# A change to a kernel

A Trainium2 kernel in raw Bass. Each change is traced through the code before it is run; then its result is given, and at the end why.

## The inputs

From the reference program:

~~~python
D_MODEL = 2048
BATCH = 1
SEQ = 256
DEPTH = 2
N_MIXERS = 2
N_HEADS = 8
HEAD_DIM = 128
V_DIM = 2 * HEAD_DIM
ATTN_WIDTH = N_HEADS * V_DIM
DIFF_QKV_COLS = 2 * N_HEADS * HEAD_DIM * 2 + N_HEADS * V_DIM
SW_GROUPS = ((128, 1), (512, 4), (2048, 16))
N_SW_GROUPS = len(SW_GROUPS)
SW_STEPS = 128
SW_GROUP_COLS = 2 * N_HEADS * HEAD_DIM + N_HEADS * V_DIM
BLOCK = 128
NUM_BUCKETS = 32
MAX_DISTANCE = 2048
D_FF = 5632
CONV_WIDTH = 3
EPS = 1e-6
NEG = -1e30
N_DIFF_LAYERS = (DEPTH + 1) // 2
N_DIL_LAYERS = DEPTH // 2
kernel_name = "hybrid_diffattn_dilated_convffn"
_drawn_inputs = setup_inputs
def setup_inputs(seed: int = 0) -> dict:
    key = jax.random.key(seed)
    ks = jax.random.split(key, 20)
    f32 = jnp.float32
    nrm = lambda k, shape, s: jax.random.normal(k, shape, f32) * s
    gain = lambda k, shape: 1.0 + 0.02 * jax.random.normal(k, shape, f32)
    return {
        "x": jax.random.normal(ks[0], (BATCH, SEQ, D_MODEL), f32),
        "rel_bias": nrm(ks[1], (NUM_BUCKETS, N_HEADS), 0.2),
        "ln_mix": gain(ks[2], (DEPTH, D_MODEL)),
        "ln_ffn": gain(ks[3], (DEPTH, D_MODEL)),
        "a_w_qkv": nrm(ks[4], (N_DIFF_LAYERS, D_MODEL, DIFF_QKV_COLS), D_MODEL ** -0.5),
        "a_q_norm": gain(ks[5], (N_DIFF_LAYERS, HEAD_DIM)),
        "a_k_norm": gain(ks[6], (N_DIFF_LAYERS, HEAD_DIM)),
        "a_lambda": nrm(ks[7], (N_DIFF_LAYERS, 4, HEAD_DIM), 0.1),
        "a_subln": gain(ks[8], (N_DIFF_LAYERS, V_DIM)),
        "a_w_o": nrm(ks[9], (N_DIFF_LAYERS, ATTN_WIDTH, D_MODEL), ATTN_WIDTH ** -0.5),
        "b_w_qkv": nrm(ks[10], (N_DIL_LAYERS, D_MODEL, N_SW_GROUPS * SW_GROUP_COLS), D_MODEL ** -0.5),
        "b_q_norm": gain(ks[11], (N_DIL_LAYERS, N_SW_GROUPS, HEAD_DIM)),
        "b_k_norm": gain(ks[12], (N_DIL_LAYERS, N_SW_GROUPS, HEAD_DIM)),
        "b_w_o": nrm(ks[13], (N_DIL_LAYERS, ATTN_WIDTH, D_MODEL), ATTN_WIDTH ** -0.5),
        "f_w_up": nrm(ks[14], (DEPTH, D_MODEL, 2 * D_FF), D_MODEL ** -0.5),
        "f_conv_w": nrm(ks[15], (DEPTH, CONV_WIDTH, 2 * D_FF), CONV_WIDTH ** -0.5),
        "f_conv_b": nrm(ks[16], (DEPTH, 2 * D_FF), 0.02),
        "f_w_down": nrm(ks[17], (DEPTH, D_FF, D_MODEL), D_FF ** -0.5),
    }
def setup_inputs(seed=0):
    import zlib
    import numpy as np
    out = dict(_drawn_inputs(seed))
    spreads = {}
    factors = {'ln_ffn': 3.289,
     'a_q_norm': 3.63,
     'a_k_norm': 4.001,
     'a_subln': 3.91,
     'b_q_norm': 23.109,
     'b_k_norm': 25.391,
     'f_conv_b': 3.319}
    for name, (base, spread) in spreads.items():
        noise = np.random.default_rng([zlib.crc32(name.encode()), seed]).standard_normal(out[name].shape)
        drawn = base * np.exp(spread * noise) if base else spread * noise
        out[name] = jnp.asarray(drawn.astype(out[name].dtype))
    for name, factor in factors.items():
        out[name] = (out[name] * factor).astype(out[name].dtype)
    return out
~~~

## The kernel

This version passes the check below. Parts that the changes do not touch are left out, as marked.

~~~python
import math
from contextlib import ExitStack, contextmanager
import numpy as np
import concourse.bass as bass
from concourse import mybir
F32 = mybir.dt.float32
F32R = mybir.dt.float32r
I32 = mybir.dt.int32
ALU = mybir.AluOpType
ACT = mybir.ActivationFunctionType
AX = mybir.AxisListType
P = 128
SEQ, D = 256, 2048
M = SEQ // P
KB = D // P
H, HD, VD = 8, 128, 256
F = 5632
FB = F // P
EPS = 1e-6
SCALE = HD ** -0.5
BUCKETS, MAX_DISTANCE = 32, 2048
GROUPS = ((128, 1), (512, 4), (2048, 16))
G = len(GROUPS)
MASKED = -1e30
LAM_INIT = 0.8 - 0.6 * math.exp(-0.3 * 0)
W = 2048
SLOTS = 4
LEAD = 2
ENTRIES = (("std", 0), ("std", 1), ("std", 2), ("std", 3), ("one", 4), ("std", 5), ("sum", 4), ("one", 6), ("sum", 6),
           ("std", 7))
FAST = (4, 6)
BY_DMA = (2, 3)
A_HEAD, B_HEAD, OUT, UP, UP_BLOCKS, DOWN = 8, 12, 16, len(ENTRIES), FB // 4, FB
A0 = 0
AO0 = A0 + H * A_HEAD
UP0 = (AO0 + OUT, 0)
DN0 = (UP0[0] + UP * UP_BLOCKS, 0)
B0 = DN0[0] + DOWN
BO0 = B0 + H * B_HEAD
UP0 = (UP0[0], BO0 + OUT)
DN0 = (DN0[0], UP0[1] + UP * UP_BLOCKS)
END = DN0[1] + DOWN
assert all(x % SLOTS == 0 for x in (A_HEAD, 2 * B_HEAD, 2 * UP, DOWN))
def up_entry(c):
    for first, end in zip(UP0, DN0):
        if first <= c < end:
            return (c - first) % UP
    return None
def kind(c):
    e = up_entry(c)
    return "std" if e is None else ENTRIES[e][0]
def by_dma(c):
    return up_entry(c) in BY_DMA
def loads_of(c):
    if A0 <= c < AO0:
        return 2 if (c - A0) % A_HEAD < 4 else 1
    if B0 <= c < BO0:
        return 3
    if up_entry(c) is not None:
        return 0 if kind(c) == "sum" else 2
    return 1
def landed(c):
    return 16 * sum(loads_of(i) for i in range(c % SLOTS, c + 1, SLOTS))
def lows(c):
    return sum(not by_dma(i) for i in range(c + 1))
def dma_lows(c, e=None):
    return sum(by_dma(i) and e in (None, up_entry(i)) for i in range(c + 1))
def sums(c):
    return sum(kind(i) == "sum" for i in range(c + 1))
TURN = 2 * UP
TURN_LOWS, TURN_DMA, TURN_SUMS = lows(UP0[0] + TURN) - lows(UP0[0]), 2 * len(BY_DMA), 2 * len(FAST)
def turn_loads(c):
    return landed(c + TURN) - landed(c) if c + TURN < DN0[0 if c < DN0[0] else 1] else 0
A_RATE, B_RATE, RATE = 16 * 3 // A_HEAD, 16 * 9 // B_HEAD, 16 // SLOTS
G_MIX, G_FFN, G_AQ, G_AK, G_BQ, G_BK, G_SUB = 0, 32, 64, 65, 66, 69, 72
GAINS = 74
ROW = 384
KINDS = 1 + G
A_STEPS = (0, 2, 3, 6)
A_LAST_STEPS = (0, 2, 3, 5)
B_STEPS = (2, 4, 6, 8)
B_LAST_STEPS = (1, 2, 4, 5)
MAGIC = 0x5F3759DF
NEWTON = 3
RSQRT_STEPS = 3 + 3 * NEWTON
# ... lines 86 to 91 left out
def shape_tables():
    onehot = np.zeros((BUCKETS, ROW), np.float32)
    for i in range(ROW):
        onehot[bucket_of(SEQ - 1 - i), i] = 1.0
    dist = P + np.arange(P)[:, None] - np.arange(SEQ)[None, :]
    masks = np.zeros((P, KINDS, SEQ), np.float32)
    masks[:, 0][dist < 0] = MASKED
    for g, (_, dil) in enumerate(GROUPS):
        masks[:, 1 + g][(dist < 0) | (dist % dil != 0) | (dist > P * dil)] = MASKED
    return {"identity": np.eye(P, dtype=np.float32), "onehot": onehot, "masks": masks}
class Chain:
    def __init__(self, engine, sem):
        self.engine, self.sem, self.n, self.offset = engine, sem, 0, 0
    def step(self, instruction):
        instruction.then_inc(self.sem, 1)
        self.n += 1
    def settle(self):
        self.engine.wait_ge(self.sem, self.n + self.offset)
    @contextmanager
    def loop(self, turn, turns, steps):
        start, self.offset = self.n, turn * steps
        yield
        assert self.n - start == steps, (self.n - start, steps)
        self.n, self.offset = start + steps * turns, 0
def trunk(nc, x, rel_bias, ln_mix, ln_ffn, a_w_qkv, a_q_norm, a_k_norm, a_lambda, a_subln, a_w_o,
          b_w_qkv, b_q_norm, b_k_norm, b_w_o, f_w_up, f_conv_w, f_conv_b, f_w_down,
          identity, onehot, masks, out):
    bias_rows = nc.dram_tensor("bias_rows", (H, ROW), F32)
    bias_wide = nc.dram_tensor("bias_wide", (P, H, ROW), F32)
    with ExitStack() as ctx:
        def sb(name, shape, dt=F32):
            return ctx.enter_context(nc.sbuf_tensor(name, shape, dt))
        def sem(name):
            return ctx.enter_context(nc.semaphore(name))
# ... lines 126 to 137 left out
        psum = ctx.enter_context(nc.psum_tensor("psum", [P, 8, 512], F32))
        phase = sb("phase", [P, 14848])
        def part(at, *dims):
            n = int(np.prod(dims))
            assert at + n <= 14848
            v = phase[:, at:at + n]
            if len(dims) == 2:
                v = v.rearrange("p (a b) -> p a b", b=dims[1])
            if len(dims) == 3:
                v = v.rearrange("p (a b c) -> p a b c", b=dims[1], c=dims[2])
            return v
# ... lines 149 to 168 left out
        b_mask = part(9728, G, SEQ)
        b_row = part(10496, SEQ)
        b_oT = part(10752, KB, SEQ)
        hT = part(0, FB, SEQ)
        u = part(11264, 2 * M, 512)
        x_f32 = part(11264, 2 * len(FAST), SEQ)
        mix_f32 = part(12288, 4, len(FAST), P)
        c_gate = part(13312, 4, SEQ)
        t_onehot = part(5632, ROW)
        t_mask = part(6016, 1, SEQ)
        t_rows = part(6272, ROW)
        t_rel = part(6656, H)
        t_lam = part(11776, 4, HD)
# ... lines 182 to 206 left out
        lo_added = {e: sem(f"w_lo_added{e}") for e in BY_DMA}
# ... lines 208 to 225 left out
        (gate_u, val_u, gate_t, val_t, gate_init, val_init, gate_taps, val_taps, silu_ready, h_ready) = (
            sem(n) for n in ("gate_u", "val_u", "gate_t", "val_t", "gate_init", "val_init", "gate_taps", "val_taps",
                             "silu_ready", "h_ready"))
        down_quarter = sem("down_quarter")
        out_done = sem("out_done")
        block = ctx.enter_context(nc.Block())
        def at_least(engine, s, value):
            if not (isinstance(value, int) and value <= 0):
                engine.wait_ge(s, value)
        def xT_bank(n, k):
            if n == 0:
                return 4 + k // 2 % 4
            return k // 2 if n == 1 else k // 2 ^ 4
        def is_turn(turn, n):
            return isinstance(turn, int) and turn == n
        def b_bank(g, odd):
            return 4 + 2 * ((g + odd) % 2)
        def up_bank(layer, odd, tile=0):
            return 4 * ((odd + layer) % 2) + 2 * tile
        def down_bank(layer, q):
            return (2 * q + 4 * (1 - layer)) % 8
        def out_bank(n, half):
            return 4 * half if n == 1 else 4 - 4 * half
        def block_of(prev, b):
            return bass.ds(prev * 4 + b, 1)
        def tiles_of(ring, slot):
            return ring[:, slot, :].rearrange("p (i c) -> p i c", i=4)
        def raw_read(engine, c, turn=0):
            if by_dma(c):
                engine.wait_ge(lo_added[up_entry(c)], 16 * dma_lows(c, up_entry(c)) + turn * 32)
            else:
                at_least(engine, lo_ready, lows(c) + turn * TURN_LOWS)
        def lo_made(engine, c, turn=0):
            raw_read(engine, c, turn)
        def chunk_used(engine, c, more=0):
            engine.wait_ge(used, c + 1 + more)
        @block.sync
        def _(sp):
            def load_x(q):
                cols = slice(512 * q, 512 * (q + 1))
                src = x[0].rearrange("(m p) d -> p m d", p=P)[:, :, cols]
                sp.dma_start(resid[:, :, cols], src).then_inc(x_in[q], 16)
            def free_slot(c, more=0):
                at_least(sp, lo_ready, lows(c - SLOTS) + more)
            def load_a_head(c, h, more=0):
                for j in range(A_HEAD):
# ... lines 272 to 282 left out
                    else:
                        src = rows[:, 4096:6144].rearrange("(k p) c -> p k c", p=P)[:, :, bass.ts(h, 256)]
                        dst = w_raw[:, slot, 0:1024].rearrange("p (k c) -> p k c", k=4)
                        sp.dma_start(dst, src).then_inc(w_in[slot], 16)
            def load_b_head(c, h, more=0):
                for j in range(B_HEAD):
# ... lines 289 to 292 left out
                    for at, n, first in ((0, HD, 0), (HD, HD, 1024), (256, VD, 2048)):
                        src = rows[:, first:first + H * n].rearrange("(k p) c -> p k c", p=P)[:, :, bass.ts(h, n)]
                        sp.dma_start(dst[:, :, at:at + n], src).then_inc(w_in[slot], 16)
            def load_out(c, w):
                for j in range(OUT):
# ... lines 298 to 301 left out
                    dst = w_raw[:, slot, :].rearrange("p (k c) -> p k c", k=2)
                    sp.dma_start(dst, src).then_inc(w_in[slot], 16)
            def load_up_block(layer, c, t, turn=0):
                for e, (what, j) in enumerate(ENTRIES):
                    if what == "sum":
                        continue
                    slot = (c + e) % SLOTS
                    raw_read(sp, c + e - SLOTS, turn)
                    rows = f_w_up[layer, 256 * j:256 * (j + 1), :].rearrange("(k p) c -> p k c", p=P)
                    dst = tiles_of(w_raw, slot)
                    sp.dma_start(dst[:, 1:3, :], rows[:, :, 0:F][:, :, bass.ts(t, 512)]).then_inc(w_in[slot], 16)
                    sp.dma_start(dst[:, 0::3, :], rows[:, :, F:2 * F][:, :, bass.ts(t, 512)]).then_inc(w_in[slot], 16)
            def load_ffn(layer):
                c = UP0[layer]
                with sp.Fori(0, UP_BLOCKS // 2) as turn:
                    load_up_block(layer, c, turn * 2, turn)
                    load_up_block(layer, c + UP, turn * 2 + 1, turn)
                load_up_block(layer, c + UP * (UP_BLOCKS - 1), UP_BLOCKS - 1)
                c = DN0[layer]
                rows = f_w_down[layer].rearrange("(t j p) c -> p t j c", p=P, j=4)
                with sp.Fori(0, DOWN // 4) as t:
                    for j in range(4):
                        slot = (c + j) % SLOTS
                        free_slot(c + j, t * 4)
                        src = rows[:, bass.ts(t, 1), j, :].rearrange("p t c -> p (t c)")
                        sp.dma_start(w_raw[:, slot, :], src).then_inc(w_in[slot], 16)
            load_a_head(A0, 0)
            with sp.Fori(1, H) as h:
# ... lines 330 to 336 left out
            for q in range(4):
                sp.wait_ge(r_add, 12 + q + 1)
                sp.dma_start(out[0].rearrange("(m p) d -> p m d", p=P)[:, :, 512 * q:512 * (q + 1)],
                             resid[:, :, 512 * q:512 * (q + 1)]).then_inc(out_done, 16)
            sp.wait_ge(out_done, 64)
        @block.gpsimd
        def _(pool):
# ... lines 344 to 354 left out
            pool.dma_start(t_mask, masks[:, 0:1, :]).then_inc(mask_in, 16)
            def tables(first, heads):
                return bass.AP(bias_wide, first * ROW + P - 1, [[H * ROW - 1, P], [ROW, heads], [1, SEQ]])
            pool.wait_ge(bias_rows_made, 1)
# ... lines 359 to 381 left out
            def up(layer):
                for c in range(UP0[layer], DN0[layer]):
                    if by_dma(c):
                        pool.wait_ge(lo_negated, dma_lows(c))
                        pool.dma_start(w_lo[:, c % SLOTS, :], w_raw[:, c % SLOTS, :],
                                       accum_op=ALU.add).then_inc(lo_added[up_entry(c)], 16)
            up(0)
            pool.wait_ge(r_add, 8)
# ... lines 390 to 395 left out
        def _(act):
            def split(c, more=0, width=W, rate=RATE):
                if c >= END:
                    return
                slot = c % SLOTS
                act.wait_ge(w_in[slot], landed(c) + more * rate)
                at_least(act, used, c - SLOTS + 1 + more)
                nc.scalar.activation(w_hi[:, slot, 0:width], w_raw[:, slot, 0:width], ACT.Copy).then_inc(hi_ready, 1)
            def split_up(c, turn):
                slot = c % SLOTS
                if kind(c) == "sum":
                    act.wait_ge(sum_ready, sums(c) + turn * TURN_SUMS)
                else:
                    act.wait_ge(w_in[slot], landed(c) + turn * turn_loads(c))
                act.wait_ge(used, c - SLOTS + 1 + turn * TURN)
                cols = slice(512 if kind(c) == "one" else 0, W)
                nc.scalar.activation(w_hi[:, slot, cols], w_raw[:, slot, cols], ACT.Copy).then_inc(hi_ready, 1)
                if by_dma(c):
                    nc.scalar.activation(w_lo[:, slot, :], w_raw[:, slot, :], ACT.Copy, scale=-1.0).then_inc(lo_negated, 1)
            def a_width(j):
                return W if j % A_HEAD < 4 else W // 2
# ... lines 417 to 431 left out
            def begin(n, gain, j, before):
                if j == 0:
                    take_xT(n, gain, 2)
                    take_xT(n, gain, 3)
                if j < 2:
                    for q in range(max(before, 2 * j), 2 * j + 2):
                        if n > 0:
                            act.wait_ge(r_add, 4 * (n - 1) + q + 1)
                        squares(n, q)
# ... lines 441 to 534 left out
            def out_proj(c, n, gain, oT, oT_act, oT_dve, attend, steps):
                chunk_used(act, c - 1)
                for j in range(OUT):
# ... lines 538 to 549 left out
                    if j in (9, 11):
                        chunk_used(act, c + j)
                        take_xT(n, gain, (j - 9) // 2)
            def take_p1(c, turn, layer, odd, tg):
                chunk_used(act, c, turn * TURN)
                nc.scalar.activation(u[:, 0, :], psum[:, up_bank(layer, 1 - odd), :], ACT.Copy).then_inc(p1_out, 1)
            def scale_u(layer, tg):
                for i in range(2 * M):
                    act.wait_ge(u_summed, 4 * tg + i + 1)
                    ins = nc.scalar.activation(u[:, i, :], u[:, i, :], ACT.Copy, scale=r_r[:, i % M:i % M + 1])
                    if i % M == M - 1:
                        ins.then_inc((gate_u, val_u)[i // M], 1)
            def mix_high(layer):
                act.wait_ge(mix_ready, layer + 1)
                nc.scalar.activation(mixT[:, :, :, 0, :], mix_f32, ACT.Copy).then_inc(mix_hi, 1)
            def conv_init(layer, odd, tile, t, tg):
                act.wait_ge((gate_t, val_t)[tile], tg + 1)
                for b in range(4):
                    ch = bass.ds(t * 4 + (FB * tile + b), 1)
                    src = psum[:, up_bank(layer, odd, tile) + b // 2, SEQ * (b % 2):SEQ * (b % 2 + 1)]
                    dst = hT[:, block_of(t, b), :] if tile else c_gate[:, b:b + 1, :]
                    nc.scalar.activation(dst, src.rearrange("p (a b) -> p a b", a=1), ACT.Identity,
                                         scale=conv[:, layer, 2, ch],
                                         bias=conv[:, layer, 3, ch]).then_inc((gate_init, val_init)[tile], 1)
            def silu(tg):
                act.wait_ge(gate_taps, tg + 1)
                nc.scalar.activation(c_gate, c_gate, ACT.Silu).then_inc(silu_ready, 1)
            def up_block(layer, n, c, odd, t, tg, turn=0):
                first, last = is_turn(t, 0), is_turn(t, UP_BLOCKS - 1)
                if first:
                    split_up(c + 2, turn)
                    begin(n, G_FFN + KB * layer, 0, 2)
                    split_up(c + 3, turn)
                    begin(n, G_FFN + KB * layer, 1, 2)
                    mix_high(layer)
                    split_up(c + 4, turn)
                    act.wait_ge(r_rstd, 2 * layer + 2)
                else:
                    scale_u(layer, tg - 1)
                    split_up(c + 3, turn)
                    conv_init(layer, 1 - odd, 0, t - 1, tg - 1)
                    conv_init(layer, 1 - odd, 1, t - 1, tg - 1)
                    split_up(c + 4, turn)
                    silu(tg - 1)
                split_up(c + 5, turn)
                if last:
                    chunk_used(act, c + 1)
                    split_h(layer, 0)
                split_up(c + 6, turn)
                if last:
                    chunk_used(act, c + 3)
                    split_h(layer, 1)
                for e in range(7, UP + 1):
                    split_up(c + e, turn)
                take_p1(c + 7, turn, layer, odd, tg)
                split_up(c + UP + 1, turn)
                if not first:
                    act.wait_ge(h_ready, tg)
                split_up(c + UP + 2, turn)
            def split_h(layer, b, t=0):
                slot = 4 * b if b == 0 else 4 + 4 * ((b - 1) % 2)
                nc.scalar.activation(xT[:, slot:slot + 4, 0, :], hT[:, bass.ds(4 * b + 8 * t, 4), :],
                                     ACT.Copy).then_inc(xs_hi, 1)
            def down(layer, c, n):
                scale_u(layer, UP_BLOCKS * (layer + 1) - 1)
                split(c + 1 + LEAD)
                conv_init(layer, 0, 0, UP_BLOCKS - 1, UP_BLOCKS * (layer + 1) - 1)
                conv_init(layer, 0, 1, UP_BLOCKS - 1, UP_BLOCKS * (layer + 1) - 1)
                silu(UP_BLOCKS * (layer + 1) - 1)
                for j in range(2, 4):
                    split(c + j + LEAD)
                act.wait_ge(h_ready, UP_BLOCKS * (layer + 1))
                with act.Fori(0, 4) as t:
                    for j in range(8):
                        split(c + 4 + j + LEAD, t * 8)
                        if j == 1:
                            chunk_used(act, c + 3, t * 8)
                            split_h(layer, 2, t)
                        if j == 5:
                            chunk_used(act, c + 7, t * 8)
                            split_h(layer, 3, t)
                for j in range(8):
                    split(c + 36 + j + LEAD)
                    if j == 1:
                        chunk_used(act, c + 35)
                        split_h(layer, 10)
                if layer == 0:
                    take_xT(n, G_MIX + KB, 0)
                    take_xT(n, G_MIX + KB, 1)
            def ffn(layer, n):
                c = UP0[layer]
                g = UP_BLOCKS * layer
                up_block(layer, n, c, 0, 0, g)
                with act.Fori(0, UP_BLOCKS // 2 - 1) as t:
                    for i in (1, 2):
                        up_block(layer, n, c + i * UP, i % 2, t * 2 + i, t * 2 + (g + i), t)
                for i in (UP_BLOCKS - 2, UP_BLOCKS - 1):
                    up_block(layer, n, c + i * UP, i % 2, i, g + i)
                down(layer, DN0[layer], n + 1)
            def b_take(c, g, h, odd, more):
                chunk_used(act, c, more)
                at_least(act, b_tqk, h)
                at_least(act, b_vheld, h)
                if is_turn(h, 0) and g == 0:
                    act.wait_ge(r_rstd, 3)
                nc.scalar.activation(b_raw[:, 2 * g, :], psum[:, b_bank(g, odd), :], ACT.Copy,
                                     scale=r_r[:, 0:1]).then_inc(b_raw_act, 1)
# ... lines 657 to 660 left out
            def b_attend(j, h, steps):
                if j == 0:
                    b_squares(h)
                if j == steps[0]:
                    act.wait_ge(b_tqk, h + 1)
                    at_least(act, b_scores, h)
                    for g in range(G):
                        at = SEQ * (g % 2)
                        ins = nc.scalar.activation(b_qT[:, g, :], psum[:, g // 2, at:at + SEQ], ACT.Copy,
                                                   scale=gains[:, G_BQ + g:G_BQ + g + 1])
                    ins.then_inc(b_qT_ready, 1)
                if j == steps[1]:
                    act.wait_ge(b_nmx, h + 1)
                    nc.scalar.activation(b_lg[:, 0:768], b_lg[:, 0:768], ACT.Exp, bias=nmx[:, 1:2],
                                         accum_out=den[:, 1:2])
                    nc.scalar.activation(b_lg[:, 768:1152], b_lg[:, 768:1152], ACT.Exp, bias=nmx[:, 0:1],
                                         accum_out=den[:, 0:1]).then_inc(b_exp, 1)
                    act.wait_ge(b_rden, h + 1)
                    nc.scalar.activation(b_lg[:, 0:768], b_lg[:, 0:768], ACT.Copy, scale=rden[:, 1:2])
                    nc.scalar.activation(b_lg[:, 768:1152], b_lg[:, 768:1152], ACT.Copy,
                                         scale=rden[:, 0:1]).then_inc(b_probs, 1)
                if j == steps[2]:
                    act.wait_ge(b_tp, h + 1)
                    at_least(act, b_pv, h)
                    nc.scalar.activation(b_pT[:, 0:4, :], psum[:, 0, :].rearrange("p (a b) -> p a b", a=4),
                                         ACT.Copy).then_inc(b_pT_act, 1)
                if j == steps[3]:
                    act.wait_ge(b_pv, h + 1)
                    nc.scalar.activation(b_oT[:, bass.ds(2 * h, 1), :],
                                         psum[:, 3, 0:SEQ].rearrange("p (a b) -> p a b", a=1),
                                         ACT.Copy).then_inc(b_oT_act, 1)
# ... lines 692 to 727 left out
        def _(dve):
            chain = Chain(dve, dve_chain)
            def split(c, more=0, width=W):
                if c >= END:
                    return
                slot = c % SLOTS
                dve.wait_ge(hi_ready, c + 1 + more)
                nc.vector.tensor_tensor(w_lo[:, slot, 0:width], w_raw[:, slot, 0:width], w_hi[:, slot, 0:width],
                                        ALU.subtract).then_inc(lo_ready, 1)
            def split_up(c, turn):
                if by_dma(c):
                    return
                slot = c % SLOTS
                dve.wait_ge(hi_ready, c + 1 + turn * TURN)
                cols = slice(512 if kind(c) == "one" else 0, W)
                nc.vector.tensor_tensor(w_lo[:, slot, cols], w_raw[:, slot, cols], w_hi[:, slot, cols],
                                        ALU.subtract).then_inc(lo_ready, 1)
            def add_weights(c, to, turn):
                b, t = tiles_of(w_raw, c % SLOTS), tiles_of(w_raw, to % SLOTS)
                dve.wait_ge(w_in[c % SLOTS], landed(c) + turn * turn_loads(c))
                raw_read(dve, to - SLOTS, turn)
                chain.step(nc.vector.tensor_tensor(t[:, 0:2, :], b[:, 1::2, :], b[:, 0:1, :].to_broadcast([P, 2, 512]),
                                                   ALU.add))
                chain.settle()
                chain.step(nc.vector.tensor_tensor(t[:, 2, :], t[:, 0, :], b[:, 3, :], ALU.add))
                chain.settle()
                nc.vector.tensor_tensor(t[:, 3, :], t[:, 2, :], b[:, 2, :], ALU.add).then_inc(sum_ready, 1)
            def mix_x(n, layer):
                dve.wait_ge(xT_hi, KB * n + 2 * FAST[-1] + 2)
                x = x_f32.rearrange("p (i k) c -> p i k c", k=2)
                a11, a12, a21, a22 = (x[:, :, k, P * m:P * (m + 1)] for m in range(M) for k in range(2))
                s1, s2, s3, s4 = (mix_f32[:, i, :, :] for i in range(4))
                nc.vector.tensor_tensor(s3, a11, a21, ALU.subtract)
                chain.step(nc.vector.tensor_tensor(s1, a21, a22, ALU.subtract))
                chain.settle()
                chain.step(nc.vector.tensor_tensor(s2, s1, a11, ALU.subtract))
                chain.settle()
                nc.vector.tensor_tensor(s4, s2, a12, ALU.add).then_inc(mix_ready, 1)
            def mix_low(layer):
                dve.wait_ge(mix_hi, layer + 1)
                nc.vector.tensor_tensor(mixT[:, :, :, 1, :], mix_f32, mixT[:, :, :, 0, :], ALU.subtract).then_inc(mix_lo, 1)
            def combine(c, turn, layer, odd, tg):
                p1, p6, p7, p5 = (psum[:, up_bank(layer, 1 - odd) + i, :] for i in range(4))
                dve.wait_ge(p1_out, tg + 1)
                chunk_used(dve, c, turn * TURN)
                chain.step(nc.vector.tensor_tensor(u[:, 1, :], p6, u[:, 0, :], ALU.add))
                chain.settle()
                chain.step(nc.vector.tensor_tensor(u[:, 2, :], p5, u[:, 1, :], ALU.subtract))
                chain.settle()
                nc.vector.tensor_tensor(u[:, 1, :], p7, u[:, 1, :], ALU.add)
                nc.vector.tensor_tensor(u[:, 3, :], u[:, 2, :], p7, ALU.subtract).then_inc(combined, 1)
            def sum_u(c, turn, layer, odd, tg):
                chunk_used(dve, c, turn * TURN)
                dve.wait_ge(combined, tg + 1)
                for i in range(2 * M):
                    nc.vector.tensor_tensor(u[:, i, :], psum[:, up_bank(layer, odd) + i, :], u[:, i, :],
                                            ALU.add).then_inc(u_summed, 1)
            def a_width(j):
                return W if j % A_HEAD < 4 else W // 2
# ... lines 787 to 822 left out
            def begin(n, gain, j):
                if j == 0:
                    take_xT(n, gain, 2)
                    take_xT(n, gain, 3)
                if j == 1:
                    rstd(n)
# ... lines 829 to 953 left out
            def taps(layer, odd, tile, t, tg):
                def row(b, first):
                    return hT[:, block_of(t, b), first:SEQ] if tile else c_gate[:, b:b + 1, first:SEQ]
                def moved(b, by):
                    at = SEQ * (b % 2)
                    return psum[:, up_bank(layer, odd, tile) + b // 2, at:at + SEQ - by].rearrange("p (a b) -> p a b", a=1)
                for b in range(4):
                    ch = bass.ds(t * 4 + (FB * tile + b), 1)
                    dve.wait_ge((gate_init, val_init)[tile], 4 * tg + 2 * (b // 2) + 2)
                    chain.step(nc.vector.scalar_tensor_tensor(
                        out=row(b, 1), in0=moved(b, 1), scalar=conv[:, layer, 1, ch], in1=row(b, 1),
                        op0=ALU.mult, op1=ALU.add))
                chain.settle()
                for b in range(4):
                    ch = bass.ds(t * 4 + (FB * tile + b), 1)
                    ins = nc.vector.scalar_tensor_tensor(
                        out=row(b, 2), in0=moved(b, 2), scalar=conv[:, layer, 0, ch], in1=row(b, 2),
                        op0=ALU.mult, op1=ALU.add)
                ins.then_inc((gate_taps, val_taps)[tile], 1)
            def gated(t, tg):
                dve.wait_ge(val_taps, tg + 1)
                dve.wait_ge(silu_ready, tg + 1)
                h = hT[:, bass.ds(t * 4, 4), :]
                nc.vector.tensor_tensor(h, c_gate, h, ALU.mult).then_inc(h_ready, 1)
            def up_block(layer, n, c, odd, t, tg, turn=0):
                first, last = is_turn(t, 0), is_turn(t, UP_BLOCKS - 1)
                if first:
                    split_up(c + 2, turn)
                    begin(n, G_FFN + KB * layer, 0)
                    mix_x(n, layer)
                    split_up(c + 3, turn)
                    begin(n, G_FFN + KB * layer, 1)
                    mix_low(layer)
                    add_weights(c + 4, c + 6, turn)
                    split_up(c + 4, turn)
                else:
                    split_up(c + 3, turn)
                    add_weights(c + 4, c + 6, turn)
                    taps(layer, 1 - odd, 0, t - 1, tg - 1)
                    taps(layer, 1 - odd, 1, t - 1, tg - 1)
                    split_up(c + 4, turn)
                    gated(t - 1, tg - 1)
                split_up(c + 5, turn)
                add_weights(c + 7, c + 8, turn)
                if last:
                    split_h(layer, 0)
                split_up(c + 6, turn)
                if last:
                    split_h(layer, 1)
                for e in range(7, UP + 1):
                    split_up(c + e, turn)
                combine(c + 8, turn, layer, odd, tg)
                split_up(c + UP + 1, turn)
                split_up(c + UP + 2, turn)
                sum_u(c + UP - 1, turn, layer, odd, tg)
            def split_h(layer, b, t=0):
                slot = 4 * b if b == 0 else 4 + 4 * ((b - 1) % 2)
                dve.wait_ge(xs_hi, splits[0] + b + 1 + 2 * t)
                nc.vector.tensor_tensor(xT[:, slot:slot + 4, 1, :], hT[:, bass.ds(4 * b + 8 * t, 4), :],
                                        xT[:, slot:slot + 4, 0, :], ALU.subtract).then_inc(xs_lo, 1)
            def down(layer, c):
                split(c + 1 + LEAD)
                taps(layer, 0, 0, UP_BLOCKS - 1, UP_BLOCKS * (layer + 1) - 1)
                taps(layer, 0, 1, UP_BLOCKS - 1, UP_BLOCKS * (layer + 1) - 1)
                gated(UP_BLOCKS - 1, UP_BLOCKS * (layer + 1) - 1)
                for j in range(2, 4):
                    split(c + j + LEAD)
                with dve.Fori(0, 4) as t:
                    for j in range(8):
                        split(c + 4 + j + LEAD, t * 8)
                        if j == 1:
                            split_h(layer, 2, t)
                        if j == 5:
                            split_h(layer, 3, t)
                for j in range(8):
                    split(c + 36 + j + LEAD)
                    if j == 1:
                        split_h(layer, 10)
                splits[0] += DOWN // 4
                for q in range(4):
                    if q < 3:
                        dve.wait_ge(down_quarter, 3 * layer + q + 1)
                    else:
                        chunk_used(dve, c + DOWN - 1)
                    add_quarter(q, (down_bank(layer, q), down_bank(layer, q) + 1))
                    if q == 2 and layer == 0:
                        take_xT(2, G_MIX + KB, 0)
                if layer == 0:
                    take_xT(2, G_MIX + KB, 1)
            def ffn(layer, n):
                c = UP0[layer]
                g = UP_BLOCKS * layer
                up_block(layer, n, c, 0, 0, g)
                with dve.Fori(0, UP_BLOCKS // 2 - 1) as t, chain.loop(t, UP_BLOCKS // 2 - 1, 28):
                    for i in (1, 2):
                        up_block(layer, n, c + i * UP, i % 2, t * 2 + i, t * 2 + (g + i), t)
                for i in (UP_BLOCKS - 2, UP_BLOCKS - 1):
                    up_block(layer, n, c + i * UP, i % 2, i, g + i)
                down(layer, DN0[layer])
            def b_take(c, g, h, odd, more):
                chunk_used(dve, c, more)
                at_least(dve, b_tqk, h)
                at_least(dve, b_vheld, h)
                nc.vector.tensor_scalar(b_raw[:, 2 * g + 1, :], psum[:, b_bank(g, odd) + 1, :], r_r[:, 1:2], None,
                                        ALU.mult).then_inc(b_raw_dve, 1)
# ... lines 1059 to 1162 left out
        def _(pe):
            def part_of(ring, slot, at, n):
                return ring[:, slot, at:at + n]
# ... lines 1166 to 1178 left out
            def begin(n, j):
                if j == 0:
                    transpose_resid(n, 2)
                    transpose_resid(n, 3)
# ... lines 1183 to 1267 left out
            def out_proj(c, n, first_read, second_read, attend, steps):
# ... lines 1269 to 1272 left out
                for j in range(OUT):
# ... lines 1274 to 1280 left out
                    if j in (8, 9):
                        transpose_resid(n, j - 8)
            def product(x, m, c, tile, o, start=False, stop=False):
                xh, xl = (x[:, h, P * m:P * (m + 1)] for h in range(2))
                hi, lo = (part_of(ring, c % SLOTS, 512 * tile, 512) for ring in (w_hi, w_lo))
# ... lines 1286 to 1288 left out
            def up_entry_of(c, e, turn, own, other):
                what, j = ENTRIES[e]
                lo_made(pe, c, turn)
                if what == "std":
                    for i, tiles in enumerate(((1, 0), (2, 3))):
                        k = 2 * j + i
                        for half, tile in enumerate(tiles):
                            for m in range(M):
                                ins = product(xT[:, k, :, :], m, c, tile, psum[:, own + 2 * half + m, :],
                                              k == 0, k == KB - 1)
                    return ins.then_inc(used, 1)
                i = FAST.index(j)
                mix = [mixT[:, s, i, :, :] for s in range(4)]
                start, stop = i == 0, i == len(FAST) - 1
                if what == "one":
                    product(xT[:, 2 * j, :, :], 0, c, 1, psum[:, other, :], start, stop)
                    product(xT[:, 2 * j + 1, :, :], 0, c, 2, psum[:, own, :])
                    return product(mix[3], 0, c, 3, psum[:, own + 2, :]).then_inc(used, 1)
                product(mix[1], 0, c, 2, psum[:, other + 1, :], start, stop)
                product(mix[2], 0, c, 1, psum[:, other + 2, :], start, stop)
                product(mix[0], 0, c, 0, psum[:, other + 3, :], start, stop)
                return product(xT[:, 2 * j + 1, :, :], 1, c, 3, psum[:, own + 1, :]).then_inc(used, 1)
# ... lines 1311 to 1319 left out
            def up_block(layer, n, c, odd, t, tg, turn=0):
                first = is_turn(t, 0)
                if not first:
                    pe.wait_ge(combined, tg)
                for e, (what, j) in enumerate(ENTRIES):
                    if first:
                        pe.wait_ge(xT_lo, KB * n + 2 * j + 2)
                    if e == 4 and first:
                        pe.wait_ge(xT_lo, KB * (n + 1))
                        pe.wait_ge(mix_lo, layer + 1)
                    if e == 4 and not first:
                        pe.wait_ge(val_taps, tg)
                    up_entry_of(c + e, e, turn, up_bank(layer, odd), up_bank(layer, 1 - odd))
                    if first:
                        begin(n, e)
                    elif e == 0:
                        turn_u(layer, 1 - odd, tg - 1)
            def down_part(layer, c, more, slot_k, quarters, first=False, last=False):
                slot = c % SLOTS
                pe.wait_ge(lo_ready, lows(c) + more)
                for q in quarters:
                    hi, lo = part_of(w_hi, slot, 512 * q, 512), part_of(w_lo, slot, 512 * q, 512)
# ... lines 1342 to 1349 left out
                return ins
            def down_chunk(layer, c, more, slot_k, last=False):
                down_part(layer, c, more, slot_k, range(4), last=last).then_inc(used, 1)
            def down(layer, c):
                def block_ready(b, t=0):
                    pe.wait_ge(xs_lo, splits[0] + b + 1 + 2 * t)
                block_ready(0)
                pe.wait_ge(combined, UP_BLOCKS * (layer + 1))
                for j in range(4):
                    down_part(layer, c + j, 0, j, (0, 1), first=(j == 0))
                    if j == 0:
                        turn_u(layer, 0, UP_BLOCKS * (layer + 1) - 1)
                for j in range(4):
                    if j == 0:
                        pe.wait_ge(gate_taps, UP_BLOCKS * (layer + 1))
                        down_part(layer, c + j, 0, j, (2,), first=True)
                        pe.wait_ge(val_taps, UP_BLOCKS * (layer + 1))
                    down_part(layer, c + j, 0, j, (3,) if j == 0 else (2, 3), first=(j == 0)).then_inc(used, 1)
                with pe.Fori(0, 4) as t:
                    for j in range(8):
                        if j % 4 == 0:
                            block_ready(1 + j // 4, t)
                        down_chunk(layer, c + 4 + j, t * 8, 4 + j)
                for j in range(8):
                    if j % 4 == 0:
                        block_ready(9 + j // 4)
                    down_chunk(layer, c + 36 + j, 0, 4 + j, last=(j == 7))
                splits[0] += DOWN // 4
            def ffn(layer, n):
                c = UP0[layer]
                g = UP_BLOCKS * layer
                up_block(layer, n, c, 0, 0, g)
                with pe.Fori(0, UP_BLOCKS // 2 - 1) as t:
                    for i in (1, 2):
                        up_block(layer, n, c + i * UP, i % 2, t * 2 + i, t * 2 + (g + i), t)
                for i in (UP_BLOCKS - 2, UP_BLOCKS - 1):
                    up_block(layer, n, c + i * UP, i % 2, i, g + i)
                down(layer, DN0[layer])
            def b_attend(j, h, steps):
                if j == steps[0]:
                    pe.wait_ge(b_qkn, h + 1)
                    at_least(pe, b_oT_act, h)
                    at_least(pe, b_oT_dve, h)
                    for g in range(G):
# ... lines 1394 to 1481 left out
            ffn(1, 3)
INPUTS = ["x", "rel_bias", "ln_mix", "ln_ffn", "a_w_qkv", "a_q_norm", "a_k_norm", "a_lambda", "a_subln", "a_w_o",
          "b_w_qkv", "b_q_norm", "b_k_norm", "b_w_o", "f_w_up", "f_conv_w", "f_conv_b", "f_w_down"]
def kernel(**inputs):
    from concourse import bacc
    from concourse.bass_utils import run_bass_kernel_spmd
    nc = bacc.Bacc("TRN2", target_bir_lowering=False, num_devices=1, dynamic_dma_scratch_size=8192)
    arrays = {name: np.ascontiguousarray(inputs[name]) for name in INPUTS}
    arrays.update(shape_tables())
    given = {n: nc.dram_tensor(f"in_{n}", a.shape, mybir.dt.from_np(a.dtype), kind="ExternalInput").ap()
             for n, a in arrays.items()}
    out = nc.dram_tensor("out", (1, SEQ, D), F32, kind="ExternalOutput").ap()
    trunk(nc, **given, out=out)
    run = run_bass_kernel_spmd(nc, [{f"in_{n}": a for n, a in arrays.items()}], core_ids=[0])
    return run.results[0]["out"]
~~~

## The check

Each version is built for the chip and then run in the instruction-level simulator with its race detector on. The run must end, and the outputs must be finite and agree with the reference within bounds. A version can fail by a data race, a semaphore race, a deadlock, NaN or inf, wrong values, a read of memory that it has not written, or a refusal by the build. The simulator fills memory that was never written with NaN and refuses most reads of bytes that still belong to an earlier tile. The race detector takes semaphore waits and drains, with what follows from them, as order. Queue order serves between TensorE's matmuls and transposes, except in the row-tile case below; on another engine it does not order a compute instruction's write after an earlier compute instruction's read, whatever the distance. It also counts as data races, when nothing orders them, two engines on one PSUM bank and 32-partition quadrant, reads included; two matmuls from different row tiles of one tiling mode into one bank and quadrant; and two Pool instructions in which different Q7 cores both read or both write the same 16 partitions, the cores being counted from each operand's start partition. A wait on an engine's compute instruction covers its earlier compute instructions. Most reads of SBUF or PSUM bytes last written under another tensor's name are refused, padding included.

## Change 1, to the kernel above

~~~diff
--- before.py
+++ after.py
@@ -26,10 +26,11 @@
 W = 2048
 SLOTS = 4
 LEAD = 2
-ENTRIES = (("std", 0), ("std", 1), ("std", 2), ("std", 3), ("one", 4), ("std", 5), ("sum", 4), ("one", 6), ("sum", 6),
-           ("std", 7))
-FAST = (4, 6)
-BY_DMA = (2, 3)
+ENTRIES = (("std", 0), ("std", 1), ("std", 2), ("one", 4), ("std", 3), ("sum", 4), ("one", 5), ("sum", 5), ("one", 6),
+           ("sum", 6), ("std", 7))
+FAST = (4, 5, 6)
+ONES, SUMS = ([e for e, (what, j) in enumerate(ENTRIES) if what == k] for k in ("one", "sum"))
+BY_DMA = (1, 2)
 A_HEAD, B_HEAD, OUT, UP, UP_BLOCKS, DOWN = 8, 12, 16, len(ENTRIES), FB // 4, FB
 A0 = 0
 AO0 = A0 + H * A_HEAD
@@ -40,7 +41,7 @@
 UP0 = (UP0[0], BO0 + OUT)
 DN0 = (DN0[0], UP0[1] + UP * UP_BLOCKS)
 END = DN0[1] + DOWN
-assert all(x % SLOTS == 0 for x in (A_HEAD, 2 * B_HEAD, 2 * UP, DOWN))
+assert all(x % SLOTS == 0 for x in (A_HEAD, 2 * B_HEAD, 4 * UP, DOWN))
 def up_entry(c):
     for first, end in zip(UP0, DN0):
         if first <= c < end:
@@ -50,7 +51,7 @@
     e = up_entry(c)
     return "std" if e is None else ENTRIES[e][0]
 def by_dma(c):
-    return up_entry(c) in BY_DMA
+    return up_entry(c) in BY_DMA and all(not first <= c < first + UP for first in UP0)
 def loads_of(c):
     if A0 <= c < AO0:
         return 2 if (c - A0) % A_HEAD < 4 else 1
@@ -67,8 +68,9 @@
     return sum(by_dma(i) and e in (None, up_entry(i)) for i in range(c + 1))
 def sums(c):
     return sum(kind(i) == "sum" for i in range(c + 1))
-TURN = 2 * UP
-TURN_LOWS, TURN_DMA, TURN_SUMS = lows(UP0[0] + TURN) - lows(UP0[0]), 2 * len(BY_DMA), 2 * len(FAST)
+TURN_BLOCKS, BEFORE = 4, 2
+TURN = TURN_BLOCKS * UP
+TURN_LOWS, TURN_SUMS = lows(UP0[0] + BEFORE * UP + TURN) - lows(UP0[0] + BEFORE * UP), TURN_BLOCKS * len(FAST)
 def turn_loads(c):
     return landed(c + TURN) - landed(c) if c + TURN < DN0[0 if c < DN0[0] else 1] else 0
 A_RATE, B_RATE, RATE = 16 * 3 // A_HEAD, 16 * 9 // B_HEAD, 16 // SLOTS
@@ -172,7 +174,7 @@
         hT = part(0, FB, SEQ)
         u = part(11264, 2 * M, 512)
         x_f32 = part(11264, 2 * len(FAST), SEQ)
-        mix_f32 = part(12288, 4, len(FAST), P)
+        mix_f32 = part(12800, 4, len(FAST), P)
         c_gate = part(13312, 4, SEQ)
         t_onehot = part(5632, ROW)
         t_mask = part(6016, 1, SEQ)
@@ -252,7 +254,7 @@
             return ring[:, slot, :].rearrange("p (i c) -> p i c", i=4)
         def raw_read(engine, c, turn=0):
             if by_dma(c):
-                engine.wait_ge(lo_added[up_entry(c)], 16 * dma_lows(c, up_entry(c)) + turn * 32)
+                engine.wait_ge(lo_added[up_entry(c)], 16 * dma_lows(c, up_entry(c)) + turn * (16 * TURN_BLOCKS))
             else:
                 at_least(engine, lo_ready, lows(c) + turn * TURN_LOWS)
         def lo_made(engine, c, turn=0):
@@ -313,10 +315,12 @@
                     sp.dma_start(dst[:, 0::3, :], rows[:, :, F:2 * F][:, :, bass.ts(t, 512)]).then_inc(w_in[slot], 16)
             def load_ffn(layer):
                 c = UP0[layer]
-                with sp.Fori(0, UP_BLOCKS // 2) as turn:
-                    load_up_block(layer, c, turn * 2, turn)
-                    load_up_block(layer, c + UP, turn * 2 + 1, turn)
-                load_up_block(layer, c + UP * (UP_BLOCKS - 1), UP_BLOCKS - 1)
+                for i in range(BEFORE):
+                    load_up_block(layer, c + i * UP, i)
+                with sp.Fori(0, 2) as turn:
+                    for i in range(BEFORE, TURN_BLOCKS + BEFORE):
+                        load_up_block(layer, c + i * UP, turn * TURN_BLOCKS + i, turn)
+                load_up_block(layer, c + (UP_BLOCKS - 1) * UP, UP_BLOCKS - 1)
                 c = DN0[layer]
                 rows = f_w_down[layer].rearrange("(t j p) c -> p t j c", p=P, j=4)
                 with sp.Fori(0, DOWN // 4) as t:
@@ -580,31 +584,24 @@
                     split_up(c + 2, turn)
                     begin(n, G_FFN + KB * layer, 0, 2)
                     split_up(c + 3, turn)
+                    mix_high(layer)
                     begin(n, G_FFN + KB * layer, 1, 2)
-                    mix_high(layer)
-                    split_up(c + 4, turn)
                     act.wait_ge(r_rstd, 2 * layer + 2)
                 else:
+                    split_up(c + 3, turn)
                     scale_u(layer, tg - 1)
-                    split_up(c + 3, turn)
+                    if not is_turn(t, 1):
+                        act.wait_ge(h_ready, tg - 1)
                     conv_init(layer, 1 - odd, 0, t - 1, tg - 1)
                     conv_init(layer, 1 - odd, 1, t - 1, tg - 1)
-                    split_up(c + 4, turn)
                     silu(tg - 1)
-                split_up(c + 5, turn)
-                if last:
-                    chunk_used(act, c + 1)
-                    split_h(layer, 0)
-                split_up(c + 6, turn)
-                if last:
-                    chunk_used(act, c + 3)
-                    split_h(layer, 1)
-                for e in range(7, UP + 1):
+                for e in range(4, UP + 1):
                     split_up(c + e, turn)
-                take_p1(c + 7, turn, layer, odd, tg)
+                    if last and e in (5, 8):
+                        chunk_used(act, c + e - 4)
+                        split_h(layer, e // 6)
+                take_p1(c + ONES[-1], turn, layer, odd, tg)
                 split_up(c + UP + 1, turn)
-                if not first:
-                    act.wait_ge(h_ready, tg)
                 split_up(c + UP + 2, turn)
             def split_h(layer, b, t=0):
                 slot = 4 * b if b == 0 else 4 + 4 * ((b - 1) % 2)
@@ -613,6 +610,7 @@
             def down(layer, c, n):
                 scale_u(layer, UP_BLOCKS * (layer + 1) - 1)
                 split(c + 1 + LEAD)
+                act.wait_ge(h_ready, UP_BLOCKS * (layer + 1) - 1)
                 conv_init(layer, 0, 0, UP_BLOCKS - 1, UP_BLOCKS * (layer + 1) - 1)
                 conv_init(layer, 0, 1, UP_BLOCKS - 1, UP_BLOCKS * (layer + 1) - 1)
                 silu(UP_BLOCKS * (layer + 1) - 1)
@@ -639,12 +637,13 @@
             def ffn(layer, n):
                 c = UP0[layer]
                 g = UP_BLOCKS * layer
-                up_block(layer, n, c, 0, 0, g)
-                with act.Fori(0, UP_BLOCKS // 2 - 1) as t:
-                    for i in (1, 2):
-                        up_block(layer, n, c + i * UP, i % 2, t * 2 + i, t * 2 + (g + i), t)
-                for i in (UP_BLOCKS - 2, UP_BLOCKS - 1):
+                for i in range(BEFORE):
                     up_block(layer, n, c + i * UP, i % 2, i, g + i)
+                with act.Fori(0, 2) as t:
+                    for i in range(BEFORE, TURN_BLOCKS + BEFORE):
+                        up_block(layer, n, c + i * UP, i % 2, t * TURN_BLOCKS + i, t * TURN_BLOCKS + (g + i), t)
+                i = UP_BLOCKS - 1
+                up_block(layer, n, c + i * UP, i % 2, i, g + i)
                 down(layer, DN0[layer], n + 1)
             def b_take(c, g, h, odd, more):
                 chunk_used(act, c, more)
@@ -982,30 +981,29 @@
                     begin(n, G_FFN + KB * layer, 0)
                     mix_x(n, layer)
                     split_up(c + 3, turn)
+                    mix_low(layer)
                     begin(n, G_FFN + KB * layer, 1)
-                    mix_low(layer)
-                    add_weights(c + 4, c + 6, turn)
-                    split_up(c + 4, turn)
+                    add_weights(c + ONES[0], c + SUMS[0], turn)
                 else:
                     split_up(c + 3, turn)
-                    add_weights(c + 4, c + 6, turn)
+                    add_weights(c + ONES[0], c + SUMS[0], turn)
                     taps(layer, 1 - odd, 0, t - 1, tg - 1)
                     taps(layer, 1 - odd, 1, t - 1, tg - 1)
-                    split_up(c + 4, turn)
-                    gated(t - 1, tg - 1)
-                split_up(c + 5, turn)
-                add_weights(c + 7, c + 8, turn)
-                if last:
-                    split_h(layer, 0)
-                split_up(c + 6, turn)
-                if last:
-                    split_h(layer, 1)
-                for e in range(7, UP + 1):
+                for e in range(4, UP):
                     split_up(c + e, turn)
-                combine(c + 8, turn, layer, odd, tg)
+                    if e == 4:
+                        add_weights(c + ONES[1], c + SUMS[1], turn)
+                    if e == 7:
+                        add_weights(c + ONES[2], c + SUMS[2], turn)
+                    if last and e in (5, 8):
+                        split_h(layer, e // 6)
+                combine(c + SUMS[-1], turn, layer, odd, tg)
+                split_up(c + UP, turn)
                 split_up(c + UP + 1, turn)
                 split_up(c + UP + 2, turn)
                 sum_u(c + UP - 1, turn, layer, odd, tg)
+                if not first:
+                    gated(t - 1, tg - 1)
             def split_h(layer, b, t=0):
                 slot = 4 * b if b == 0 else 4 + 4 * ((b - 1) % 2)
                 dve.wait_ge(xs_hi, splits[0] + b + 1 + 2 * t)
@@ -1043,12 +1041,13 @@
             def ffn(layer, n):
                 c = UP0[layer]
                 g = UP_BLOCKS * layer
-                up_block(layer, n, c, 0, 0, g)
-                with dve.Fori(0, UP_BLOCKS // 2 - 1) as t, chain.loop(t, UP_BLOCKS // 2 - 1, 28):
-                    for i in (1, 2):
-                        up_block(layer, n, c + i * UP, i % 2, t * 2 + i, t * 2 + (g + i), t)
-                for i in (UP_BLOCKS - 2, UP_BLOCKS - 1):
+                for i in range(BEFORE):
                     up_block(layer, n, c + i * UP, i % 2, i, g + i)
+                with dve.Fori(0, 2) as t, chain.loop(t, 2, 16 * TURN_BLOCKS):
+                    for i in range(BEFORE, TURN_BLOCKS + BEFORE):
+                        up_block(layer, n, c + i * UP, i % 2, t * TURN_BLOCKS + i, t * TURN_BLOCKS + (g + i), t)
+                i = UP_BLOCKS - 1
+                up_block(layer, n, c + i * UP, i % 2, i, g + i)
                 down(layer, DN0[layer])
             def b_take(c, g, h, odd, more):
                 chunk_used(dve, c, more)
@@ -1324,10 +1323,10 @@
                 for e, (what, j) in enumerate(ENTRIES):
                     if first:
                         pe.wait_ge(xT_lo, KB * n + 2 * j + 2)
-                    if e == 4 and first:
+                    if e == ONES[0] and first:
                         pe.wait_ge(xT_lo, KB * (n + 1))
                         pe.wait_ge(mix_lo, layer + 1)
-                    if e == 4 and not first:
+                    if e == ONES[0] and not first:
                         pe.wait_ge(val_taps, tg)
                     up_entry_of(c + e, e, turn, up_bank(layer, odd), up_bank(layer, 1 - odd))
                     if first:
@@ -1378,12 +1377,13 @@
             def ffn(layer, n):
                 c = UP0[layer]
                 g = UP_BLOCKS * layer
-                up_block(layer, n, c, 0, 0, g)
-                with pe.Fori(0, UP_BLOCKS // 2 - 1) as t:
-                    for i in (1, 2):
-                        up_block(layer, n, c + i * UP, i % 2, t * 2 + i, t * 2 + (g + i), t)
-                for i in (UP_BLOCKS - 2, UP_BLOCKS - 1):
+                for i in range(BEFORE):
                     up_block(layer, n, c + i * UP, i % 2, i, g + i)
+                with pe.Fori(0, 2) as t:
+                    for i in range(BEFORE, TURN_BLOCKS + BEFORE):
+                        up_block(layer, n, c + i * UP, i % 2, t * TURN_BLOCKS + i, t * TURN_BLOCKS + (g + i), t)
+                i = UP_BLOCKS - 1
+                up_block(layer, n, c + i * UP, i % 2, i, g + i)
                 down(layer, DN0[layer])
             def b_attend(j, h, steps):
                 if j == steps[0]:
@@ -1485,7 +1485,7 @@
 def kernel(**inputs):
     from concourse import bacc
     from concourse.bass_utils import run_bass_kernel_spmd
-    nc = bacc.Bacc("TRN2", target_bir_lowering=False, num_devices=1, dynamic_dma_scratch_size=8192)
+    nc = bacc.Bacc("TRN2", target_bir_lowering=False, num_devices=1, dynamic_dma_scratch_size=4096)
     arrays = {name: np.ascontiguousarray(inputs[name]) for name in INPUTS}
     arrays.update(shape_tables())
     given = {n: nc.dram_tensor(f"in_{n}", a.shape, mybir.dt.from_np(a.dtype), kind="ExternalInput").ap()
~~~

### Trace

**Step 1. Hunks in order.**
- `ENTRIES`: 10 becomes 11 entries; ones at 3, 6, 8, sums at 5, 7, 9. `FAST` has three members, `BY_DMA` is entries 1 and 2.
- Assert: `4 * UP` replaces `2 * UP`.
- `by_dma`: false in block 0 of each layer.
- `TURN` is 4 blocks, `BEFORE` 2; `TURN_DMA` goes.
- `mix_f32` moves to 12800 and grows; `x_f32` grows through `FAST`.
- `raw_read`: 64 per turn on `lo_added`.
- SP loop: blocks 0, 1, then 2 turns of 4, then block 10; ACT, DVE and PE the same.
- ACT `up_block`: splits reordered, `h_ready` wait moved before `conv_init`; same wait added in `down`.
- DVE `up_block`: third `add_weights`, `gated` moved to the end.
- PE: waits move from e == 4 to `ONES[0]`.
- `dynamic_dma_scratch_size` 8192 to 4096.

**Step 2. Chunk numbers and slots.** UP = 11, so 121 up chunks per layer: UP0[0] = 80, DN0[0] = 201, B0 = 245, BO0 = 341, UP0[1] = 357, DN0[1] = 478, END = 522. The assert sees 8, 24, 44, 44, all multiples of 4. A turn of 44 keeps every slot. Blocks are 0, 1, 2 to 5, 6 to 9, 10: eleven, and `i % 2` keeps its parity across a turn of four.

**Step 3. Turn constants.** `TURN_LOWS` is measured from block 2: 4 × 9 = 36. A read of c−4 at block 2 names block 1's chunks; plus 36 it names block 5's, also at 9 lows per block. `TURN_SUMS` = 12. `turn_loads`: stepping 4 through 44 chunks meets each entry once per slot, 8 loading entries × 2 × 16 = 256 in every slot. The largest static chunk is in block 6; plus 44 it lies in block 10, below DN0. `lo_added[e]` rises 16 per block, 64 per turn. All agree.

**Step 4. First block and DMA lows.** `split_up(c + 2)` starts block 0, so chunks c and c+1 come from the preceding `out_proj`. Its split lines are partly left out, but plain `split` never negates. Entry 1 being excluded in block 0 closes this. Block 0's ACT splits c+12 and c+13 are block 1's entries 1 and 2, split by `split_up`, negated, and added by the pool, whose unrolled `up` uses the same `by_dma`. DVE skips them.

**Step 5. Chain steps.** A later block takes 3 adds × 2, two taps × 4, and 2 in `combine`: 6 + 8 + 2 = 16. `chain.loop(t, 2, 16 * TURN_BLOCKS)` expects 64. The assert holds.

**Step 6. Raw slots of the sums.** Sum c+5 goes in the slot of c+1, with `raw_read(c+1)`; c+7 in the slot of c+3; c+9 in the slot of c+5. Is c+3's raw data overwritten too early? `split_up(c + 3)` precedes `add_weights(c + 3, c + 5)`, so `lo_ready` for c+3 does not cover the add's reads. Its first step reads tiles 0, 1, 3 and is settled; its second reads tile 3 and is settled. Its third reads tile 2. The second add's first step writes only tiles 0 and 1; tile 2 is written after `chain.settle()` on that step, and a wait on an engine's compute instruction covers its earlier compute instructions. The third read is therefore ordered, in block 0 as well, where no taps intervene.

The source c+6 is reloaded as c+10 after `lo_ready` of c+6, which follows its add. Source c+8 is added after e == 7 and split at e == 8; reload c+12 waits for that split. Sum c+9 waits for the low of c+5, made at e == 5. Closed.

**Step 7. Circular waits.** PE entry 3 needs `val_taps` of the prior block. DVE reaches taps after `split_up(c + 3)` and the first add. These need c+3 landed, hence the low of c−1, made before the prior `combine`, and c+1's DMA. ACT's split of c+3 needs chunk c−1 used. `scale_u` needs the prior `sum_u`; PE turns u after entry 0. No term needs entry 3. In the later range ACT's c+e needs c+e−4 used; c+11 needs c+7. `take_p1` needs c+8, and DVE's `combine` needs c+9, whose low is made at e == 9. DVE splits c+11 after `combine`, and PE needs `combined` before c+11 anyway. At the last block ACT's c+13 needs c+9 used. No cycle is found.

**Step 8. Does `gated` at the end leave c_gate exposed?** Block t on ACT overwrites c_gate for t−1. Gating of t−2 runs at the end of DVE block t−1 and brings `h_ready` to tg−1. ACT waits exactly that, except at t == 1, where the layer has gated nothing. `down` waits 11(layer+1)−1, the gate of block 9 done at the end of block 10. Gating itself waits `val_taps` and `silu_ready`, which ACT reaches first. In the last block `split_h` reads h of blocks 0 and 1, long gated. Its xT slots 0 to 3 wait for chunk c+1 and slots 4 to 7 for c+4, which is std 3 at entry 4. Closed.

**Step 9. Phase overlaps.** `x_f32` is 11264 to 12800, `mix_f32` 12800 to 14336, inside 14848. `mix_f32` now covers c_gate (13312 to 14336) and u's last row. The first c_gate write, at block 1, waits `gate_t`, which follows `gate_u`, `u_summed` and thus DVE's `mix_low`; ACT's `mix_high` precedes `mix_hi`, which `mix_low` awaited. u's row 3 is written after chunk c+9, which PE ran after `mix_lo`. In layer 1 the old b_oT readers end before the chunks and residual work that precede the transposes. All views are of one tensor, `phase`. The squares' scratch, which could meet the widened range, is left out.

**Step 10. Block 0 order.** DVE: `mix_x`, split c+3, `mix_low`, `begin` 1. ACT: split c+3, `mix_high`, `begin` 1. `mix_x` needs highs from `begin` 0, `mix_low` needs `mix_high`, and `rstd` needs the later squares. Both queues agree.

**Step 11. PSUM.** Each own bank gets start at std 0 and stop at std 7, the last entry. The other banks start at i == 0 and stop at i == 2. As the Trainium skill's PSUM page states, a start clears the whole bank's bits on its quadrants; each group has its own bank. Entry 3 writes the other banks only after `val_taps`, or in block 0 after all `xT_lo`, so conv and transpose readers are done. ACT reads p1 while entry 9 writes banks other+1 to other+3. `combine` awaits both. No conflict.

**Step 12. Space and hidden shapes.** If mixT follows `FAST`, it grows 4 × 2 × 128 × 4 = 4096 bytes, exactly what the scratch gives up; its declaration is left out. The accumulating DMA has 128 rows of 8 KiB, 8 rows per engine. The skill's DMA page describes the carveout but gives no capacity for 4096 bytes. `take_xT` is left out as well; the per-pair banks and `2 * FAST[-1] + 2` fit a per-pair rule.

**Step 13. Forecast.** No printed line yields a fault. The riskiest access is the second add's write into c+3's raw slot, closed by `chain.settle()` in `add_weights`; next is the c_gate overwrite, closed by `act.wait_ge(h_ready, tg - 1)`. What remains is the halved scratch and the unseen scratch areas. A pass is expected.

Verdict before the run: it passes the check (chance of passing: 77 in 100).

### Result

The version passed the check. It also gave the right result on a Trainium2 chip.

## Why change 1 passed

A near version failed with a data race:

~~~text
RaceCondition: Single-core race (core 0)
WRITE(phase) without proper synchronization with prior op READ(phase) which is DVE instruction #884, but this WRITE is only synchronized with DVE instructions through #883.
Prior Instruction I-7335 : DVE TensorTensor wait:S[silu_ready]>=10 out=[dt.float32@phase_set+9216:[[14848, 128], [1, 1024]]] in=[dt.float32@phase_set+13312:[[14848, 128], [1, 1024]], dt.float32@phase_set+9216:[[14848, 128], [1, 1024]]] op=AluOpType.mult  update:S[h_ready]++1
[cut]
~~~

From that version to this one (the hunks that bear on the fault; 5 others are left out):

~~~diff
--- before.py
+++ after.py
@@ -611,4 +611,5 @@
                 scale_u(layer, UP_BLOCKS * (layer + 1) - 1)
                 split(c + 1 + LEAD)
+                act.wait_ge(h_ready, UP_BLOCKS * (layer + 1) - 1)
                 conv_init(layer, 0, 0, UP_BLOCKS - 1, UP_BLOCKS * (layer + 1) - 1)
                 conv_init(layer, 0, 1, UP_BLOCKS - 1, UP_BLOCKS * (layer + 1) - 1)
~~~

The change moves `gated(t - 1, tg - 1)` to the end of DVE's `up_block`, after `sum_u`. So gating block 9 of layer 0 runs after the last `u_summed` increment of block 10. ACT's `down` then runs `scale_u`, which waits on `u_summed`, and `conv_init(layer, 0, 0, ...)`, which overwrites `c_gate`. That is the easiest place to break, because nothing in `up_block` covers it. The added `act.wait_ge(h_ready, UP_BLOCKS * (layer + 1) - 1)` in `down` closes it: 10 in layer 0, met only by the gate of block 9; 21 in layer 1.

The near version lacks that line. Its message names the read: I-7335, a DVE multiply with `silu_ready` >= 10, reading 13312 (`c_gate`) and writing 9216 (hT row 36, block 9). The writer is cut, but the first later write of `c_gate` in the code is the gate `conv_init` in `down`, and the added wait stands directly before it. "Only synchronized ... through #883" fits an order that reaches the last `sum_u` instruction and stops before the gate, #884.

Inside `up_block`, `act.wait_ge(h_ready, tg - 1)` does the same job. In the kernel before the change, `gated` stood ahead of the later splits, `combine` and `sum_u`, so the `u_summed` wait covered it. ACT's `act.wait_ge(h_ready, tg)` near the end of `up_block` covered it too; the change takes that line out. The deciding rule is from the check and the message: a wait on an engine's compute instruction covers its earlier compute instructions, not later ones.

The trace in hindsight. The forecast was right. Step 8 decided it: it found that gating moved to the end of the block, counted `h_ready` to tg−1, and named the `down` wait of 11(layer+1)−1 as the cover for block 9's gate. That is the line whose absence broke the near version. Step 13 ranked the second add's raw-slot write first and quoted only the `up_block` wait, although the near run shows `down` to be the exposed place.

Steps 4, 9, 10 and 12 rested partly on left-out lines: `out_proj`, the squares' scratch, `take_xT`, the declaration of mixT. The build and run settle the space and the 4096-byte scratch for this program.

To carry over. When a read of a shared buffer moves later on its engine, past the increment that later writers rely on, check every writer, including the epilogue outside the loop body, for a wait on an increment at or after that read.
